# A change to a kernel

A Trainium2 kernel in raw Bass. Each change is traced through the code before it is run; then its result is given, and at the end why.

## The inputs

From the reference program:

~~~python
D_MODEL = 1024
BATCH = 1
SEQ = 256
DEPTH = 2
HEAD_DIM = 64
HEADS_A = 8
HEADS_B = 8
HEADS_C = 8
WIDTH = HEADS_A * HEAD_DIM
N_BRANCH = 3
ROPE_DIM = HEAD_DIM // 4
ROPE_THETA = 500000.0
MOBA_BLOCK = 256
MOBA_TOPK = 3
MOBA_Q_CHUNK = 32
IDX_HEADS = 8
IDX_DIM = 64
DSA_TOPK_MAX = 256
Q_BLOCK = 128
RMS_EPS = 1e-6
SECTION_SIZES = (
    WIDTH, WIDTH, WIDTH, WIDTH,
    WIDTH, WIDTH, WIDTH, WIDTH,
    WIDTH, WIDTH, WIDTH, WIDTH,
    IDX_HEADS * IDX_DIM, IDX_DIM, IDX_HEADS,
    HEADS_C,
    N_BRANCH * D_MODEL,
)
D_IN = sum(SECTION_SIZES)
SPLIT_POINTS = tuple(int(v) for v in np.cumsum(SECTION_SIZES)[:-1])
GRID_W = 64
CTX_LEN = 256
N_FOURIER_GROUPS = 4
FOURIER_GROUP_DIM = D_MODEL // 8
FOURIER_WIDTH = N_FOURIER_GROUPS * FOURIER_GROUP_DIM
N_SGU_HEADS = 4
SGU_HEAD_DIM = D_MODEL // 8
SGU_WIDTH = N_SGU_HEADS * SGU_HEAD_DIM
CHUNK = 128
EVEN_IN_WIDTH = FOURIER_WIDTH + 2 * SGU_WIDTH
EVEN_OUT_WIDTH = FOURIER_WIDTH + SGU_WIDTH
NA_HEADS = 16
def setup_inputs(seed=0):
    out = dict(first_inputs(seed))
    for name, value in second_inputs(seed + 1).items():
        if name != "x":
            out[name + "_2"] = value
    return out
def setup_inputs(seed=0):
    import zlib
    import numpy as np
    out = dict(_drawn_inputs(seed))
    spreads = {}
    factors = {'norm_gain': 3.842,
     'even_b_s_2': 3.418,
     'odd_q_g_2': 8.0,
     'odd_k_g_2': 8.0,
     'odd_rpb_2': 38.052,
     'ffn_conv_b_2': 8.0}
    for name, (base, spread) in spreads.items():
        noise = np.random.default_rng([zlib.crc32(name.encode()), seed]).standard_normal(out[name].shape)
        drawn = base * np.exp(spread * noise) if base else spread * noise
        out[name] = __import__('jax').numpy.asarray(drawn.astype(out[name].dtype))
    for name, factor in factors.items():
        out[name] = (out[name] * factor).astype(out[name].dtype)
    return out
~~~

## The kernel

This version passes the check below. Parts that the changes do not touch are left out, as marked.

~~~python
from contextlib import ExitStack
import numpy as np
import concourse.bass as bass
from concourse import mybir
F32 = mybir.dt.float32
F32R = mybir.dt.float32r
ALU = mybir.AluOpType
ACT = mybir.ActivationFunctionType
AX = mybir.AxisListType
P = 128
D = 1024
KC = D // P
SEQ = 256
CTX = 256
DEPTH = 2
HD = 64
WIDTH = 512
Q_IDX0 = 12 * WIDTH
K_IDX0 = Q_IDX0 + 512
W_IDX0 = K_IDX0 + HD
MERGE0 = W_IDX0 + 16
D_FF = 2816
FC = D_FF // P
EPS = 1e-6
SCALE = HD ** -0.5
NEG = -1.0e30
FILL = -3.0e38
TAKEN = -3.4e38
TOPK = 64
DMA_SCRATCH = 16 * 1024
SBUF_BYTES = 224 * 1024
SLOTS = 4
UNIT = 2048
BANKS = 3
ADA_COL = 256
SUM_COL = 384
ADA_UNITS = 24
PACK = 12
S_AT = 2 * (PACK - 1)
AHEAD = 2
ROWS = {}
# ... lines 42 to 46 left out
VROWS = 384
assert _n <= VROWS
def constants():
# ... lines 50 to 91 left out
    t["window"] = np.ascontiguousarray(np.tile(win, (2, 4))[:, ::-1])
    return t
class Steps:
    def __init__(self, known=None):
        self.known = known or {}
        self.names = {}
        self.count = {"start": 0, "layer": 0, "end": 0}
        self.part = "start"
        self.layer = 0
    def step(self, *names):
        self.count[self.part] += 1
        for name in names:
            self.names[(self.part, name)] = self.count[self.part]
        return 1
    def again(self):
        self.count["layer"] = 0
    def total(self, part):
        return self.known.get(part, 0)
    def value(self, part, n):
        per = self.total("layer")
        if part == "start":
            return per + n
        if part == "layer":
            if self.part == "layer":
                return self.layer * per + (per + self.total("start") + n)
            return per + self.total("start") + (DEPTH - 1) * per + n
        return per + self.total("start") + DEPTH * per + n
    def latest(self, *names):
        if self.part == "end":
            return max(self.at(x.lstrip("<"), before=x[0] == "<") for x in names)
        n = [self.known.get(("layer", x.lstrip("<")), 0) - (self.total("layer") if x[0] == "<" else 0) for x in names]
        return self.layer * self.total("layer") + (self.total("layer") + self.total("start") + max(n))
    def at(self, name, before=False):
        if before and self.part == "layer":
            return self.layer * self.total("layer") + (self.total("start") + self.known.get(("layer", name), 0))
        for part in (self.part, "layer", "start"):
            if (part, name) in self.known and not (before and part == "end"):
                return self.value(part, self.known[(part, name)])
        assert not self.known, name
        return 1
    def last(self):
        return self.value(self.part, self.count[self.part])
    def learned(self):
        return {**self.names, **self.count}
SETS = {"a": 0, "b": 1, "c": 0}
UNSCALED = ("qi", "qa", "ka", "va", "vb", "qb", "kb")
def layer_units():
    units = [("qi", 0), ("qi", 1)]
    for s in ("qa", "ka", "va", "vb", "qb", "kb", "ga", "gb", "qc", "kc", "vc", "gc"):
        units += [(s, i) for i in range(2)]
    for n in range(2):
        for half in range(2):
            units += [("gate", n * 4 + half * 2), ("gate", n * 4 + half * 2 + 1), ("branch", n * 2 + half)]
    units += [("gate", i) for i in range(8, 12)] + [("branch", 4), ("branch", 5)]
    units += [("out", i) for i in range(4)]
    return units
BATCHES = [(x, qt, hg) for x in "iabc" for qt in range(2) for hg in range(2)]
def layer_order():
    order, ada = [], [0]
    def ada_unit(n=1):
        for _ in range(n):
            order.append(("ada", ada[0]))
            ada[0] += 1
    for n, (kind, i) in enumerate(layer_units()):
        order.append(("unit", kind, i))
        k = (n - 6) // 2
        if n % 2 == 0 and 4 <= k < len(BATCHES) and BATCHES[k][1]:
            order.append(("turn", k, 1))
        if n % 2 == 0:
            ada_unit()
        if n == 2 * PACK - 1:
            order.append(("ada turn", 0))
        if n == 0:
            order.append(("sumsq",))
        if n == 4:
            order.append(("h", 1))
        if n in (7, 8):
            order.append(("h low", n - 7))
        k = (n - 4) // 2
        if n >= 4 and n % 2 == 0:
            if k < len(BATCHES):
                order.append(("scores", k))
            if 4 <= k - 1 < len(BATCHES):
                order.append(("values", k - 1))
        if n >= 5 and n % 2 == 1:
            if 4 <= k - 1 < len(BATCHES):
                order.append(("o low", k - 1))
            if 4 <= k < len(BATCHES):
                order.append(("turn", k, 0))
        if n == 1:
            order += [("spread",), ("small",), ("rope", "qi")]
        if n == 2:
            order += [("h", 0), ("small turn",), ("rope", "ki")]
        if n == 3:
            order.append(("csum",))
        if n in (3, 5):
            order.append(("rope", {3: "qa", 5: "ka"}[n]))
        if n in (11, 13):
            order.append(("rope", {11: "qb", 13: "kb"}[n]))
        if 6 <= n <= 9:
            order.append(("topk", 0, n - 6))
        if 14 <= n <= 17:
            order.append(("topk", 1, n - 14))
        if n in (42, 43):
            order += [("merged", 2 * (n - 42)), ("merged", 2 * (n - 42) + 1)]
        if n >= 44:
            order.append(("x gain", n - 44))
# ... lines 199 to 206 left out
ORDER = layer_order()
UNITS = [(kind, i) for what, *rest in ORDER if what == "unit" for kind, i in [rest]]
assert len(UNITS) % SLOTS == 0
JOBS = {}
# ... lines 211 to 217 left out
JOB_AT = {n: job for job, n in JOBS.items()}
NORM = {"eo": "01", "down0": "10", "wo": "11"}
SUMS_INSIDE = {("eo", 0, 1): ("01", 0), ("down0", KC + 4, 1): ("10", 0)}
def by_pool(tag, s, c):
    return c % 2 == 1 if (tag, s) in (("01", 1), ("10", 1), ("11", 0)) else True
def end_order():
    order = [("ctx turn", b) for b in range(4)] + [("final sums",)]
# ... lines 225 to 227 left out
    def units(kind, n):
        for i in range(n):
            order.append(("unit", kind, i))
    def part(kind, i, s, *chunks):
        order.append(("part", kind, i, s))
        order.extend((what, NORM[kind], c, s) for c in chunks for what in ("squares", "sums"))
    def chunks(tag, s, first, last):
        order.extend(("chunk", tag, s, c) for c in range(first, last))
    def norm(tag, s):
        order.append(("norm sum", tag, s))
        order.append(("norm spread", tag, s))
        chunks(tag, s, 0, KC)
# ... lines 240 to 317 left out
    for kind in ("nk", "nv"):
# ... lines 319 to 339 left out
END = end_order()
END_UNITS = list(dict.fromkeys((rest[0], rest[1]) for what, *rest in END if what in ("unit", "part")))
END_U = {name: u for u, name in enumerate(END_UNITS)}
def end_jobs(kind, i=0):
    return 1 if kind in ("nq", "up1", "down0", "down1") or kind == "wo" and i < 3 else 2
END_JOBS = {}
# ... lines 346 to 351 left out
END_JOB_AT = {n: job for job, n in END_JOBS.items()}
def end_evacuator(kind, j):
    if kind in ("f", "u", "vs", "nq", "nk", "nv"):
        return "act"
    return "dve"
def evacuator(kind):
    return "dve" if kind in ("branch", "out", "ga", "gb", "gc") else "act"
def mod_col(part):
    return part * KC
def program(nc, ins, out, known):
    with ExitStack() as ctx:
        at = [DMA_SCRATCH]
        def sb(name, shape, dt=F32, offset=None):
            size = 4 * int(np.prod(shape[1:]))
            if offset is None:
                offset = at[0]
                at[0] += (size + 31) // 32 * 32
            return nc.alloc_sbuf_tensor_at(name, shape, dt, offset=offset)
        def bank(name, shape):
            return ctx.enter_context(nc.psum_tensor(name, shape, F32))
        def sem(name):
            return ctx.enter_context(nc.semaphore(name))
# ... lines 374 to 397 left out
        qk = [sb(f"qk{s}", [P, 8, SEQ]) for s in range(2)]
# ... lines 399 to 409 left out
        gates = [t[:, :, :].rearrange("p (a b) t -> p a b t", a=2)[:, i, :, :] for t in (scaled, probs[0]) for i in range(2)]
        rope = sb("rope", [P, 2, SEQ])
# ... lines 412 to 432 left out
        token_rstd1 = sb("token_rstd1", [P, 2])
# ... lines 434 to 449 left out
        at[0] = base
# ... lines 451 to 509 left out
        bank_g = [banks_g[:, i, :] for i in range(BANKS)]
# ... lines 511 to 514 left out
        pe_steps, act_steps, dve_steps, pool_steps = (sem(f"{n}_steps") for n in ("pe", "act", "dve", "pool"))
# ... lines 516 to 529 left out
        pe_, act_, dve_, pool_ = (Steps(known.get(n)) for n in ("pe", "act", "dve", "pool"))
        every = (pe_, act_, dve_, pool_)
        def enter(part, layer=0):
            for s in every:
                s.part, s.layer = part, layer
        def loaded(u, layer):
            return layer * (16 * len(UNITS) // SLOTS) + 16 * (u // SLOTS + 1)
        def streams(kind_or_n):
            return 1 if kind_or_n in ("nq", "wo", "up1", "down1") else 2
        end_value, so_far = [], [16 * DEPTH * len(UNITS) // SLOTS] * SLOTS
        for u, (kind, i) in enumerate(END_UNITS):
            so_far[u % SLOTS] += 32 if kind in ("up0", "up1") else 16
            end_value.append(so_far[u % SLOTS])
        def size(kind):
            return FC // 2 * P if kind in ("down0", "down1") else UNIT
        x_streams = (x_t, c_t)
        def ctx_bank(b):
            return [bank_s[:, 0:2, :], bank_s[:, 2:4, :], bank_t[:, :, :].rearrange("p (j t) n -> p j (t n)", j=2),
                    bank_g[2].rearrange("p (j t) -> p j t", j=2)][b]
        END_LOADS = 4
        def backwards(t):
            dims = [list(d) for d in t.ap]
            n = dims[-1][1]
            return bass.AP(t.tensor, t.offset + n - 1, dims[:-1] + [[-1, n]])
        def conv_col(ly, tap, i):
            n = ROWS["conv_b"] + ly * FC + i if tap == 3 else ROWS["conv_w"] + (ly * 3 + tap) * FC + i
            return vec[:, n:n + 1]
        def spread_bank(c):
            return [bank_s[:, 0:2, :].rearrange("p a k -> p (a k)"), bank_s[:, 2:4, :].rearrange("p a k -> p (a k)"),
                    bank_t[:, :, :].rearrange("p a b -> p (a b)"), bank_o][c % 4]
        def near_banks(b):
            return bank_s[:, :, :].rearrange("p (e a) k -> p e (a k)", e=2) if b % 2 == 0 else banks_g[:, 1:3, :]
        block = ctx.enter_context(nc.Block())
        CONSTS = 6
# ... lines 564 to 572 left out
                def columns(c0, n):
                    return w_in_l[:, :, c0:c0 + n]
# ... lines 575 to 645 left out
        def _(pe):
# ... lines 647 to 659 left out
            def sum_squares(layer):
                pe.wait_ge(dve_steps, dve_.at("gated15", before=True))
                pe.wait_ge(x_squared, layer * 3 + 3)
                for t in range(2):
                    for j in range(2):
                        last = nc.tensor.matmul(bank_o[:, SUM_COL + t:SUM_COL + t + 1],
                                                qk[0][:, j, t * P:t * P + P], ones[:, 0:1],
                                                start=j == 0, stop=j == 1)
                last.then_inc(pe_steps, pe_.step("sumsq"))
# ... lines 669 to 866 left out
            def lanes(t):
                return t[:, :].rearrange("p (a b) -> p a b", a=4)
            def bank_empty(k):
                if k < BANKS:
                    n = len(JOBS) - BANKS + k
                    if evacuator(JOB_AT[n][0]) == "dve":
                        pe.wait_ge(dve_steps, dve_.at(f"empty{n}", before=True))
                    else:
                        pe.wait_ge(act_steps, act_.at(f"empty{n}", before=True))
                elif end_evacuator(*END_JOB_AT[k - BANKS][::2]) == "dve":
                    pe.wait_ge(dve_steps, dve_.at(f"empty{k - BANKS}"))
                else:
                    pe.wait_ge(act_steps, act_.at(f"empty{k - BANKS}"))
            def products(to, wh, wl, ah, al, c, m0, s_, kcs):
                for n, (w, a) in enumerate(((wl, ah), (wh, al), (wh, ah))):
                    mm = nc.tensor.matmul(to, w[:, c, m0:m0 + P], a[:, c, s_ * SEQ:s_ * SEQ + SEQ],
                                          start=c == 0 and n == 0, stop=c == kcs - 1 and n == 2)
                return mm
# ... lines 885 to 897 left out
            def norm_sum(tag, s_):
                pe.wait_ge(dve_steps, dve_.at(f"added{tag}{s_} {KC - 1}"))
                if tag == "11":
                    pe.wait_ge(act_steps, act_.at("near turned15 1"))
                for t in (2 * s_, 2 * s_ + 1):
                    mm = nc.tensor.matmul(bank_m[:, t:t + 1], h2[:, 0, t * P:t * P + P], ones[:, 0:1],
                                          start=True, stop=True)
                mm.then_inc(pe_steps, pe_.step(f"sumsq{tag}{s_}"))
            def norm_spread(tag, s_):
                pe.wait_ge(dve_steps, dve_.at(f"token rstd{tag}{s_}"))
                for t in (2 * s_, 2 * s_ + 1):
                    mm = nc.tensor.matmul(bank_t[:, t, :], token_rstd[:, t:t + 1].to_broadcast([P, P]), ident[:, :],
                                          start=True, stop=True)
                mm.then_inc(pe_steps, pe_.step(f"spread{tag}{s_}"))
            def halves(u):
                return (t[:, u % SLOTS, :].rearrange("p (c n) -> p c n", c=KC) for t in (w_hi, w_lo))
# ... lines 914 to 949 left out
            for what, *arg in END:
# ... lines 951 to 1020 left out
                elif what == "unit":
# ... lines 1022 to 1059 left out
                    for j in range(end_jobs(kind, i)):
# ... lines 1061 to 1075 left out
                        else:
                            chunks = 1 if nt == 512 or down else 2 // end_jobs(kind, i)
                            for m, s_ in [(m, s_) for m in range(chunks) for s_ in range(n_s)]:
                                m0 = (j * chunks + m) * P
                                to = gb[:, (m + s_) * SEQ:(m + s_ + 1) * SEQ]
                                for c in range(kcs):
                                    if a_ready and j == 0 and m == 0 and s_ == int(kind == "nk"):
                                        pe.wait_ge(dve_steps, dve_.at(a_ready[c]))
                                    for n, (w, a) in enumerate(((wl, ah), (wh, al), (wh, ah))):
                                        last = nc.tensor.matmul(to, w[:, c, m0:m0 + P],
                                                                a[:, c, s_ * SEQ:s_ * SEQ + SEQ],
                                                                start=c == 0 and n == 0,
                                                                stop=c == kcs - 1 and n == 2)
                        last.then_inc(pe_steps, pe_.step(f"job{k}", f"unit{u}"))
                elif what == "ctx":
                    pe.wait_ge(ctx_loaded, 16)
# ... lines 1092 to 1155 left out
                elif what == "qk spread":
                    x, half = arg
                    nt = SEQ if x == "q" else 512
                    pe.wait_ge(dve_steps, dve_.at(f"rstd{x}"))
                    for c in range(4 * half, 4 * half + 4):
                        r = slice(32 * (c % 4), 32 * (c % 4) + 32)
# ... lines 1162 to 1168 left out
                elif what == "near turn":
                    b, = arg
                    pe.wait_ge(act_steps, act_.at(f"near exp{b}"))
                    for hf in range(2):
                        if b:
                            pe.wait_ge(act_steps, act_.at(f"near turned{b - 1} {hf}"))
                        for kt in range(2):
                            for e in range(2):
                                dst = bank_t[:, 2 * kt + e, :] if hf == 0 else lanes(bank_m)[:, 2 * kt + e, :]
                                t0 = (2 * hf + kt) * P
                                last = nc.tensor.transpose(dst, near_p[b % 3][:, e, t0:t0 + P], ident[:, :])
                        last.then_inc(pe_steps, pe_.step(f"near turn{b} {hf}"))
                elif what == "near values":
                    b, = arg
# ... lines 1183 to 1198 left out
                elif what == "finish":
                    pe.wait_ge(dve_steps, dve_.at(f"empty{len(END_JOBS) - 1}"))
                    for b in range(4):
                        t, c4 = divmod(b, 2)
# ... lines 1203 to 1209 left out
        def _(act):
            enter("start")
            act.sem_inc(act_steps, act_.total("layer") or 1)
            act.dma_start(rope[:, :, :], ins["rope"]).then_inc(consts_loaded, 16)
            act.dma_start(causal[:, :, :], ins["causal"]).then_inc(consts_loaded, 16)
            act.dma_start(upto[:, :, :], ins["upto"]).then_inc(consts_loaded, 16)
# ... lines 1216 to 1222 left out
            def squares(i):
                nc.scalar.activation(qk[0][:, 2 * i:2 * i + 2, :], x_t[:, 2 * i:2 * i + 2, :], ACT.Square
                                     ).then_inc(act_steps, act_.step(f"squares{i}"))
# ... lines 1226 to 1240 left out
            cc = vec[:, ROWS["c"]:ROWS["c"] + 16].rearrange("p (s c) -> p s c", s=2)
            nc.scalar.activation(s_f[:, :, :], cc, ACT.Tanh, scale=0.5).then_inc(act_steps, act_.step("s tanh"))
            for i in range(4):
                act.wait_ge(dve_start, i + 1)
                squares(i)
            act.wait_ge(pool_steps, pool_.at("s cols"))
            act.wait_ge(dve_start, 5)
            for s in range(2):
                nc.scalar.activation(s_cols[:, :, S_AT + s], s_f[:, s, :], ACT.Copy, scale=0.5
                                     ).then_inc(act_steps, act_.step("s cols"))
            for layer in range(DEPTH):
                enter("layer", layer)
                act_.again()
                def high(u):
                    if u < AHEAD:
                        act.wait_ge(raw_loaded[u % SLOTS], loaded(u, layer + 1))
                    else:
                        act.wait_ge(raw_loaded[u % SLOTS], loaded(u, layer))
                    act.wait_ge(pe_steps, pe_.at(f"unit{(u - SLOTS) % len(UNITS)}", before=AHEAD <= u < SLOTS))
                    nc.scalar.activation(w_hi[:, u % SLOTS, :], raw[:, u % SLOTS, :], ACT.Copy
                                         ).then_inc(act_steps, act_.step(f"hi{u}"))
                u = 0
                for what, *arg in ORDER:
                    if what == "unit":
                        kind, i = arg
                        if u + AHEAD < len(UNITS):
                            high(u + AHEAD)
                        for j in range(2 if kind == "branch" else 1):
                            k = JOBS[(kind, i, j)]
                            gb = bank_g[k % BANKS][:, :].rearrange("p (m t) -> p m t", m=2)
                            if kind == "qi":
                                dst = qk[1][:, 2 * i:2 * i + 2, :]
                            elif kind[0] == "q" or kind[0] == "k":
                                if i == 0 and kind in ("qb", "qc"):
                                    act.wait_ge(pe_steps, pe_.at("scores3" if kind == "qb" else "scores7"))
                                c = (0 if kind[0] == "q" else 4) + 2 * i
                                dst = qk[SETS[kind[1]]][:, c:c + 2, :]
                            elif kind[0] == "v":
                                dst = v[SETS[kind[1]]][:, :, i * 256:i * 256 + 256]
                            elif kind == "gate":
                                if i == 0:
                                    act.wait_ge(dve_steps, dve_.at("rope kb"))
                                if 2 <= i < 10:
                                    act.wait_ge(dve_steps, dve_.at(f"empty{JOBS[('branch', (i - 2) // 2, i % 2)]}"))
                                dst = gates[i - 8 if i >= 10 else i % 2]
                            elif kind[0] == "g":
                                if kind == "gc" and i == 0:
                                    act.wait_ge(dve_steps, dve_.at("gated7"))
                                dst = g[SETS[kind[1]]][:, 2 * i:2 * i + 2, :]
                            else:
                                continue
                            act.wait_ge(pe_steps, pe_.at(f"job{k}"))
                            if kind[0] == "g":
                                nc.scalar.activation(dst, gb, ACT.Tanh, scale=0.5).then_inc(
                                    act_steps, act_.step(f"tanh{k}", f"empty{k}"))
                            elif kind in UNSCALED and kind[0] == "v":
                                if kind == "va" and i == 0:
                                    act.wait_ge(dve_steps, dve_.at("token rstd"))
                                for t in range(2):
                                    nc.scalar.activation(dst[:, t, :], gb[:, t, :], ACT.Copy,
                                                         scale=token_rstd1[:, t:t + 1]
                                                         ).then_inc(act_steps, act_.step(f"empty{k}"))
                            else:
                                nc.scalar.activation(dst, gb, ACT.Copy).then_inc(act_steps, act_.step(f"empty{k}"))
                        u += 1
                    elif what == "ada":
                        i, = arg
                        act.wait_ge(pe_steps, pe_.at(f"ada{i}"))
                        dst = ada_row[:, :]
                        if i % PACK == 0:
                            act.wait_ge(pe_steps, pe_.at(f"ada turn{1 - i // PACK}", before=i == 0))
                            dst = ada_sum[:, :]
                        elif i != 1:
                            act.wait_ge(pool_steps, pool_.at(f"ada sum{i - 1 - (i % PACK == 1)}"))
                        k = JOBS[("ada", i, 0)]
                        nc.scalar.activation(dst, bank_g[k % BANKS][:, 0:256], ACT.Copy
                                             ).then_inc(act_steps, act_.step(f"empty{k}", f"ada row{i}"))
                    elif what == "squares":
                        i, = arg
                        act.wait_ge(dve_steps, dve_.at(f"empty{JOBS[('out', i, 0)]}"))
                        squares(i)
                        if i >= 2:
                            high(i - 2)
                    elif what == "x gain":
                        i, = arg
                        act.wait_ge(dve_steps, dve_.at(f"empty{JOBS[('out', i, 0)]}"))
                        if layer == DEPTH - 1 and i >= 2:
                            act.wait_ge(x_squared, 2 * i + 4)
# ... lines 1329 to 1336 left out
                    elif what == "ctx prep" and layer == DEPTH - 1:
# ... lines 1338 to 1348 left out
                        else:
                            t = i - 2
                            act.wait_ge(ctx_ready, 6)
                            nc.scalar.activation(c_n[:, t, :], c_in[:, t, :], ACT.Copy,
                                                 scale=token_rstd[:, 2 + t:3 + t]).then_inc(ctx_ready, 1)
                    elif what == "sumsq":
                        act.wait_ge(pe_steps, pe_.at("sumsq"))
                        nc.scalar.activation(token_root1[:, :], bank_o[:, SUM_COL:SUM_COL + 2], ACT.Sqrt,
                                             scale=1.0 / D, bias=eps[:, 0:1]).then_inc(act_steps, act_.step("root"))
                        act.wait_ge(small_loaded, layer * 16 + 16)
                        act.wait_ge(pe_steps, pe_.at("small", before=True))
# ... lines 1360 to 1362 left out
                    elif what == "spread":
                        act.wait_ge(pe_steps, pe_.at("spread"))
                        nc.scalar.activation(rstd_b[:, :], bank_o[:, 0:SEQ], ACT.Copy
                                             ).then_inc(act_steps, act_.step("rstd b"))
                    elif what == "h":
                        half, = arg
                        c = slice(4 * half, 4 * half + 4)
                        act.wait_ge(dve_steps, dve_.at(f"h{4 * half + 3}"))
                        if half == 0:
                            act.wait_ge(pe_steps, pe_.at(f"unit{len(UNITS) - 1}", before=True))
                        nc.scalar.activation(h_hi[:, c, :], h[:, c, :], ACT.Copy
                                             ).then_inc(act_steps, act_.step(f"h hi{half}"))
# ... lines 1375 to 1379 left out
                    elif what == "small turn":
                        act.wait_ge(pe_steps, pe_.at("small turn"))
                        nc.scalar.activation(ki[:, :], bank_m[:, 0:SEQ], ACT.Copy
                                             ).then_inc(act_steps, act_.step("ki"))
# ... lines 1384 to 1413 left out
                    elif what == "turn":
                        k, kt = arg
                        act.wait_ge(pe_steps, pe_.at(f"turn{k} {kt}"))
                        nc.scalar.activation(probs_t[:, kt, :, :], bank_t[:, :, :], ACT.Copy
                                             ).then_inc(act_steps, act_.step(f"turned{k} {kt}"))
# ... lines 1419 to 1425 left out
                    elif what == "merged":
                        q, = arg
                        if q == 0:
                            act.wait_ge(pe_steps, pe_.at(f"job{JOBS[('gate', 11, 0)]}"))
                        c = slice(2 * q, 2 * q + 2)
                        act.wait_ge(dve_steps, dve_.at(f"empty{JOBS[('branch', 4 + q // 2, q % 2)]}"))
                        nc.scalar.activation(h_hi[:, c, :], h[:, c, :], ACT.Copy, scale=0.5
                                             ).then_inc(act_steps, act_.step(f"merged hi{q}"))
            enter("end")
            def high(u):
                n = size(END_UNITS[u][0])
                act.wait_ge(raw_loaded[u % SLOTS], end_value[u])
                act.wait_ge(pe_steps, pe_.at(f"unit{len(UNITS) - SLOTS + u if u < SLOTS else u - SLOTS}",
                                             before=u < SLOTS))
                nc.scalar.activation(w_hi[:, u % SLOTS, 0:n], raw[:, u % SLOTS, 0:n], ACT.Copy
                                     ).then_inc(act_steps, act_.step(f"hi{u}"))
            def load_bias(n):
                qt, h4 = divmod(n, 4)
                for r in range(2):
                    src = bass.AP(ins["rpb"].tensor, ((2 * qt + r) * 16 + 4 * h4) * 4 * 31, [[1, 64], [31, 16], [1, 64]])
                    act.dma_start(bias[n % 3][64 * r:64 * r + 64, :, :].rearrange("p h (i k) -> p (h i) k", i=4),
                                  src).then_inc(bias_loaded[n % 3], 16)
            def silu(ly, i):
                act.wait_ge(dve_steps, dve_.at(f"conv{ly} {i}"))
                n = SEQ * streams(f"up{ly}")
                nc.scalar.activation(conv[:, i % 2, 0:n], conv[:, i % 2, 0:n], ACT.Silu
                                     ).then_inc(act_steps, act_.step(f"silu{ly} {i}"))
            def hidden_high(ly, i):
                act.wait_ge(dve_steps, dve_.at(f"hidden{ly} {i}"))
                if i == FC // 2:
                    act.wait_ge(pe_steps, pe_.at(f"job{END_JOBS[(f'down{ly}', KC - 1, 0)]}"))
                n = SEQ * streams(f"up{ly}")
                nc.scalar.activation(f_hi[:, i % (FC // 2), 0:n], hidden[:, i % 2, 0:n], ACT.Copy
                                     ).then_inc(act_steps, act_.step(f"f hi{ly} {i}"))
            for what, *arg in END:
                if what in ("ahead", "ahead hi"):
                    high(END_U[tuple(arg)])
                elif what == "part" and arg[0] == "vs":
                    kind, i, j = arg
                    k = END_JOBS[(kind, i, j)]
                    act.wait_ge(pe_steps, pe_.at(f"job{k}"))
                    nc.scalar.activation(v_s[:, 2 * j:2 * j + 2, i * 256:i * 256 + 256],
                                         bank_g[k % BANKS].rearrange("p (t n) -> p t n", t=2), ACT.Gelu_apprx_tanh
                                         ).then_inc(act_steps, act_.step(f"empty{k}"))
                elif what == "ctx h":
                    c, = arg
                    act.wait_ge(pe_steps, pe_.at(f"ctx turn{c // 2}"))
                    nc.scalar.activation(h2[:, c, SEQ:2 * SEQ], ctx_bank(c // 2)[:, c % 2, :], ACT.Identity,
                                         scale=m_gain[:, c, 1:2], bias=mod[:, 0, mod_col(0) + c, 1:2]
# ... lines 1475 to 1644 left out
                elif what == "near exp":
                    b, = arg
                    if b == 0:
                        act.wait_ge(pe_steps, pe_.at(f"job{END_JOBS[('nv', 3, 1)]}"))
                        load_bias(2)
                    if b >= 2 and b % 2 == 0 and b // 2 + 2 < 8:
# ... lines 1651 to 1653 left out
                    if b >= 3:
                        act.wait_ge(pe_steps, pe_.at(f"near turn{b - 3} 1"))
                    for e in range(2):
                        nc.scalar.activation(near_p[b % 3][:, e, :], near_banks(b)[:, e, :], ACT.Exp,
                                             bias=near_max[:, b % 2, e:e + 1], accum_out=near_sum[:, b % 2, e:e + 1]
                                             ).then_inc(act_steps, act_.step(f"near exp{b}"))
                elif what == "near turn":
                    b, = arg
                    for hf in range(2):
                        act.wait_ge(pe_steps, pe_.at(f"near turn{b} {hf}"))
                        src = bank_t[:, :, :] if hf == 0 else bank_m[:, :].rearrange("p (a b) -> p a b", a=4)
                        nc.scalar.activation(near_pt[:, b % 2, 2 * hf:2 * hf + 2, :, :].rearrange(
# ... lines 1666 to 1689 left out
        def _(pool):
# ... lines 1691 to 1698 left out
            for layer in range(DEPTH):
# ... lines 1700 to 1702 left out
                for what, *arg in ORDER:
# ... lines 1704 to 1719 left out
                    else:
                        pool.wait_ge(act_steps, act_.at(f"empty{JOBS[(x, 1, 0)]}"))
                    pool.wait_ge(dve_steps, dve_.at(before))
                    nc.gpsimd.tensor_tensor(scaled[:, 0:n, :], src, rope_r[:, 0:1, :].to_broadcast([P, n, SEQ]), ALU.mult
# ... lines 1724 to 1726 left out
            for what, *arg in END:
# ... lines 1728 to 1735 left out
                if what == "norm spread":
                    pool.wait_ge(act_steps, act_.at(f"rstd{arg[0]}{arg[1]}"))
                if what == "chunk" and by_pool(*arg):
                    tag, s_, c = arg
# ... lines 1740 to 1743 left out
        def _(dve):
# ... lines 1745 to 1748 left out
            def add_squares(i, n):
                if i > 1:
                    dve.wait_ge(x_squared, n)
                to = qk[0][:, 0:2, :]
                nc.vector.tensor_tensor(to, to, qk[0][:, 2 * i:2 * i + 2, :], ALU.add).then_inc(x_squared, 1)
            def x_low(c, gains):
                dve.wait_ge(act_steps, act_.at(f"x hi{c}"))
                nc.vector.scalar_tensor_tensor(o_lo[:, c, :], x_t[:, c, :], gains[:, c:c + 1],
                                               o_hi[:, c, :].bitcast(F32), ALU.mult, ALU.subtract
                                               ).then_inc(x_gained, 1)
            def first_low(u):
                dve.wait_ge(act_steps, act_.at(f"hi{u}"))
                nc.vector.tensor_tensor(w_lo[:, u % SLOTS, :], raw[:, u % SLOTS, :],
                                        w_hi[:, u % SLOTS, :].bitcast(F32), ALU.subtract).then_inc(first_lo, 1)
# ... lines 1763 to 1765 left out
            for b in range(4):
# ... lines 1767 to 1771 left out
                if b == 0:
                    first_low(0)
            dve.wait_ge(act_steps, act_.at("s tanh"))
            cc = vec[:, ROWS["c"]:ROWS["c"] + 16].rearrange("p (s c) -> p s c", s=2)
            nc.vector.scalar_tensor_tensor(s_f[:, :, :], s_f[:, :, :], 1.0, cc, ALU.add, ALU.mult
# ... lines 1777 to 1783 left out
            for layer in range(DEPTH):
                enter("layer", layer)
                dve_.again()
                def low(u):
                    dve.wait_ge(act_steps, act_.at(f"hi{u}"))
                    nc.vector.tensor_tensor(w_lo[:, u % SLOTS, :], raw[:, u % SLOTS, :],
                                            w_hi[:, u % SLOTS, :].bitcast(F32), ALU.subtract
                                            ).then_inc(dve_steps, dve_.step(f"lo{u}"))
# ... lines 1792 to 1796 left out
                nc.vector.tensor_copy(ada_bias[:, :], vec[:, layer * 48 + ROWS["ada_b"]:layer * 48 + ROWS["ada_b"] + 48]
                                      ).then_inc(dve_steps, dve_.step("ada bias"))
                nc.vector.tensor_copy(fbias_now[:, :], fbias[:, layer:layer + 1, :]
                                      ).then_inc(dve_steps, dve_.step("fbias"))
                def normalize(k):
                    nk = P * (BATCHES[k][1] + 1)
                    dve.wait_ge(act_steps, act_.at(f"exp{k}"))
                    own()
                    nc.vector.reciprocal(rowinv[:, :], rowsum[:, k % 2, :]).then_inc(dve_steps, dve_.step("rowinv"))
                    own()
                    pb = probs[k % 2][:, :, 0:nk]
                    nc.vector.tensor_tensor(pb, pb, rowinv[:, :].rearrange("p (s o) -> p s o", o=1).to_broadcast(
                        [P, 4, nk]), ALU.mult).then_inc(dve_steps, dve_.step(f"probs{k}"))
                u = 0
                pending = None
                for what, *arg in ORDER:
                    if what == "unit":
                        kind, i = arg
                        if pending is not None:
                            normalize(pending)
                            pending = None
                        if u + AHEAD < len(UNITS):
                            low(u + AHEAD)
                        for j in range(2 if kind == "branch" else 1):
                            k = JOBS[(kind, i, j)]
                            if evacuator(kind) != "dve":
                                continue
                            gb = bank_g[k % BANKS][:, :].rearrange("p (m t) -> p m t", m=2)
                            dve.wait_ge(pe_steps, pe_.at(f"job{k}"))
                            if kind == "branch":
                                n, half = divmod(i, 2)
                                gt = gates[2 + j if i == 5 else j]
                                dve.wait_ge(act_steps, act_.at(f"empty{JOBS[('gate', 2 * i + j, 0)]}"))
                                c = 4 * half + 2 * j
                                own()
                                dst = branch_y[:, :, :] if n else h[:, c:c + 2, :]
                                nc.vector.scalar_tensor_tensor(dst, gt, 1.0, gb, ALU.add, ALU.mult).then_inc(
                                    dve_steps, dve_.step("y", *([] if n else [f"empty{k}"])))
                                if n:
                                    own()
                                    nc.vector.tensor_tensor(h[:, c:c + 2, :], h[:, c:c + 2, :], branch_y[:, :, :],
# ... lines 1838 to 1842 left out
                            else:
                                gg = g[SETS[kind[1]]][:, 2 * i:2 * i + 2, :]
                                dve.wait_ge(act_steps, act_.at(f"tanh{k}"))
                                nc.vector.scalar_tensor_tensor(gg, gg, 1.0, gb, ALU.add, ALU.mult).then_inc(
                                    dve_steps, dve_.step(f"empty{k}"))
# ... lines 1848 to 1874 left out
                    elif what == "sumsq":
                        dve.wait_ge(act_steps, act_.at("root"))
                        nc.vector.reciprocal(token_rstd1[:, :], token_root1[:, :]).then_inc(
                            dve_steps, dve_.step("token rstd"))
                        dve.wait_ge(act_steps, act_.at("small hi"))
                        nc.vector.tensor_tensor(w_small_lo[:, :, :], w_small[:, :, :], w_small_hi[:, :, :].bitcast(F32),
                                                ALU.subtract).then_inc(dve_steps, dve_.step("small lo"))
                    elif what == "spread":
                        dve.wait_ge(act_steps, act_.at("rstd b"))
                        nc.vector.tensor_tensor(rope_r[:, :, :], rope[:, :, :],
                                                rstd_b[:, :].rearrange("p (o t) -> p o t", o=1).to_broadcast([P, 2, SEQ]),
                                                ALU.mult).then_inc(dve_steps, dve_.step("rope r"))
                    elif what == "h":
                        half, = arg
# ... lines 1889 to 1899 left out
                    elif what == "small turn":
                        dve.wait_ge(pe_steps, pe_.at("small turn"))
                        wf = bank_o[:, 0:32].rearrange("p (t n) -> p t n", t=2)
                        for t in range(2):
# ... lines 1904 to 1923 left out
                    elif what == "rope":
# ... lines 1925 to 1931 left out
                        else:
                            dve.wait_ge(act_steps, act_.at(f"empty{JOBS[(x, 1, 0)]}"))
                        own()
                        plain()
# ... lines 1936 to 1943 left out
                        nc.vector.tensor_tensor(buf, turned[:, 0:n, :], scaled[:, 0:n, :], ALU.add
                                                ).then_inc(dve_steps, dve_.step("rope " + x))
                    elif what == "scores":
                        k, = arg
# ... lines 1948 to 2048 left out
            def low(u):
                n = size(END_UNITS[u][0])
                dve.wait_ge(act_steps, act_.at(f"hi{u}"))
                nc.vector.tensor_tensor(w_lo[:, u % SLOTS, 0:n], raw[:, u % SLOTS, 0:n],
                                        w_hi[:, u % SLOTS, 0:n].bitcast(F32), ALU.subtract
                                        ).then_inc(dve_steps, dve_.step(f"lo{u}"))
            def multiply(ly, i):
                n = SEQ * streams(f"up{ly}")
                job = END_JOBS[(f"up{ly}", i, 1 if ly == 0 else 0)]
                vb = bank_g[job % BANKS][:, 0:512] if ly == 0 else bank_g[job % BANKS][:, SEQ:2 * SEQ]
                dve.wait_ge(act_steps, act_.at(f"silu{ly} {i}"))
                dve.wait_ge(pe_steps, pe_.at(f"job{job}"))
                own()
                nc.vector.tensor_tensor(hidden[:, i % 2, 0:n], conv[:, i % 2, 0:n], vb, ALU.mult).then_inc(
                    dve_steps, dve_.step(f"hidden{ly} {i}", f"empty{job}"))
            def hidden_low(ly, i):
                n = SEQ * streams(f"up{ly}")
                dve.wait_ge(act_steps, act_.at(f"f hi{ly} {i}"))
                nc.vector.tensor_tensor(f_lo[:, i % (FC // 2), 0:n], hidden[:, i % 2, 0:n],
                                        f_hi[:, i % (FC // 2), 0:n].bitcast(F32), ALU.subtract
                                        ).then_inc(dve_steps, dve_.step(f"f lo{ly} {i}"))
# ... lines 2070 to 2082 left out
            def near_reciprocal(b):
                dve.wait_ge(act_steps, act_.at(f"near exp{b}"))
                nc.vector.reciprocal(near_inv[:, b % 4, :], near_sum[:, b % 2, :]).then_inc(
                    dve_steps, dve_.step(f"near inv{b}"))
# ... lines 2087 to 2311 left out
def vectors(inputs):
    parts = [inputs["norm_gain"], inputs["final_gain"], inputs["norm1_g_2"], inputs["norm2_g_2"],
             inputs["ffn_conv_w_2"], inputs["ffn_conv_b_2"], inputs["c_2"], inputs["c_ctx_2"],
             inputs["odd_q_g_2"], inputs["odd_q_g_2"], inputs["odd_k_g_2"], inputs["odd_k_g_2"],
             np.zeros(6 * P, np.float32), inputs["ada_b_2"]]
    flat = np.concatenate([np.asarray(a).reshape(-1) for a in parts])
    return np.concatenate([flat, np.zeros(VROWS * P - flat.size, np.float32)]).reshape(VROWS, P)
def kernel(**inputs):
# ... lines 2320 to 2332 left out
    def build(known):
        nc = bacc.Bacc("TRN2", target_bir_lowering=False, num_devices=1)
        ins = {n: nc.dram_tensor(n, a.shape, mybir.dt.from_np(a.dtype), kind="ExternalInput").ap()
               for n, a in arrays.items()}
        out = nc.dram_tensor("out", (1, SEQ, D), F32, kind="ExternalOutput").ap()
        return nc, program(nc, ins, out, known)
# ... lines 2339 to 2344 left out
~~~

## The check

Each version is built for the chip and then run in the instruction-level simulator with its race detector on. The run must end, and the outputs must be finite and agree with the reference within bounds. A version can fail by a data race, a semaphore race, a deadlock, NaN or inf, wrong values, a read of memory that it has not written, or a refusal by the build. The simulator fills memory that was never written with NaN and refuses most reads of bytes that still belong to an earlier tile.

## Change 1, to the kernel above

~~~diff
--- before.py
+++ after.py
@@ -134,6 +134,7 @@
     def learned(self):
         return {**self.names, **self.count}
 SETS = {"a": 0, "b": 1, "c": 0}
+LATE = ("qc", 0)
 UNSCALED = ("qi", "qa", "ka", "va", "vb", "qb", "kb")
 def layer_units():
     units = [("qi", 0), ("qi", 1)]
@@ -155,8 +156,8 @@
     for n, (kind, i) in enumerate(layer_units()):
         order.append(("unit", kind, i))
         k = (n - 6) // 2
-        if n % 2 == 0 and 4 <= k < len(BATCHES) and BATCHES[k][1]:
-            order.append(("turn", k, 1))
+        if n % 2 == 0 and 4 <= k < len(BATCHES):
+            order.append(("turn", k, 0))
         if n % 2 == 0:
             ada_unit()
         if n == 2 * PACK - 1:
@@ -169,15 +170,17 @@
             order.append(("h low", n - 7))
         k = (n - 4) // 2
         if n >= 4 and n % 2 == 0:
+            if 4 <= k - 1 < len(BATCHES) and BATCHES[k - 1][1]:
+                order.append(("turn", k - 1, 1))
             if k < len(BATCHES):
                 order.append(("scores", k))
             if 4 <= k - 1 < len(BATCHES):
                 order.append(("values", k - 1))
+        if (kind, i) == LATE:
+            order.append(("late",))
         if n >= 5 and n % 2 == 1:
             if 4 <= k - 1 < len(BATCHES):
                 order.append(("o low", k - 1))
-            if 4 <= k < len(BATCHES):
-                order.append(("turn", k, 0))
         if n == 1:
             order += [("spread",), ("small",), ("rope", "qi")]
         if n == 2:
@@ -1259,50 +1262,55 @@
                     act.wait_ge(pe_steps, pe_.at(f"unit{(u - SLOTS) % len(UNITS)}", before=AHEAD <= u < SLOTS))
                     nc.scalar.activation(w_hi[:, u % SLOTS, :], raw[:, u % SLOTS, :], ACT.Copy
                                          ).then_inc(act_steps, act_.step(f"hi{u}"))
+                def evacuate(kind, i):
+                    for j in range(2 if kind == "branch" else 1):
+                        k = JOBS[(kind, i, j)]
+                        gb = bank_g[k % BANKS][:, :].rearrange("p (m t) -> p m t", m=2)
+                        if kind == "qi":
+                            dst = qk[1][:, 2 * i:2 * i + 2, :]
+                        elif kind[0] == "q" or kind[0] == "k":
+                            if i == 0 and kind in ("qb", "qc"):
+                                act.wait_ge(pe_steps, pe_.at("scores3" if kind == "qb" else "scores7"))
+                            c = (0 if kind[0] == "q" else 4) + 2 * i
+                            dst = qk[SETS[kind[1]]][:, c:c + 2, :]
+                        elif kind[0] == "v":
+                            dst = v[SETS[kind[1]]][:, :, i * 256:i * 256 + 256]
+                        elif kind == "gate":
+                            if i == 0:
+                                act.wait_ge(dve_steps, dve_.at("rope kb"))
+                            if 2 <= i < 10:
+                                act.wait_ge(dve_steps, dve_.at(f"empty{JOBS[('branch', (i - 2) // 2, i % 2)]}"))
+                            dst = gates[i - 8 if i >= 10 else i % 2]
+                        elif kind[0] == "g":
+                            if kind == "gc" and i == 0:
+                                act.wait_ge(dve_steps, dve_.at("gated7"))
+                            dst = g[SETS[kind[1]]][:, 2 * i:2 * i + 2, :]
+                        else:
+                            continue
+                        act.wait_ge(pe_steps, pe_.at(f"job{k}"))
+                        if kind[0] == "g":
+                            nc.scalar.activation(dst, gb, ACT.Tanh, scale=0.5).then_inc(
+                                act_steps, act_.step(f"tanh{k}", f"empty{k}"))
+                        elif kind in UNSCALED and kind[0] == "v":
+                            if kind == "va" and i == 0:
+                                act.wait_ge(dve_steps, dve_.at("token rstd"))
+                            for t in range(2):
+                                nc.scalar.activation(dst[:, t, :], gb[:, t, :], ACT.Copy,
+                                                     scale=token_rstd1[:, t:t + 1]
+                                                     ).then_inc(act_steps, act_.step(f"empty{k}"))
+                        else:
+                            nc.scalar.activation(dst, gb, ACT.Copy).then_inc(act_steps, act_.step(f"empty{k}"))
                 u = 0
                 for what, *arg in ORDER:
                     if what == "unit":
                         kind, i = arg
                         if u + AHEAD < len(UNITS):
                             high(u + AHEAD)
-                        for j in range(2 if kind == "branch" else 1):
-                            k = JOBS[(kind, i, j)]
-                            gb = bank_g[k % BANKS][:, :].rearrange("p (m t) -> p m t", m=2)
-                            if kind == "qi":
-                                dst = qk[1][:, 2 * i:2 * i + 2, :]
-                            elif kind[0] == "q" or kind[0] == "k":
-                                if i == 0 and kind in ("qb", "qc"):
-                                    act.wait_ge(pe_steps, pe_.at("scores3" if kind == "qb" else "scores7"))
-                                c = (0 if kind[0] == "q" else 4) + 2 * i
-                                dst = qk[SETS[kind[1]]][:, c:c + 2, :]
-                            elif kind[0] == "v":
-                                dst = v[SETS[kind[1]]][:, :, i * 256:i * 256 + 256]
-                            elif kind == "gate":
-                                if i == 0:
-                                    act.wait_ge(dve_steps, dve_.at("rope kb"))
-                                if 2 <= i < 10:
-                                    act.wait_ge(dve_steps, dve_.at(f"empty{JOBS[('branch', (i - 2) // 2, i % 2)]}"))
-                                dst = gates[i - 8 if i >= 10 else i % 2]
-                            elif kind[0] == "g":
-                                if kind == "gc" and i == 0:
-                                    act.wait_ge(dve_steps, dve_.at("gated7"))
-                                dst = g[SETS[kind[1]]][:, 2 * i:2 * i + 2, :]
-                            else:
-                                continue
-                            act.wait_ge(pe_steps, pe_.at(f"job{k}"))
-                            if kind[0] == "g":
-                                nc.scalar.activation(dst, gb, ACT.Tanh, scale=0.5).then_inc(
-                                    act_steps, act_.step(f"tanh{k}", f"empty{k}"))
-                            elif kind in UNSCALED and kind[0] == "v":
-                                if kind == "va" and i == 0:
-                                    act.wait_ge(dve_steps, dve_.at("token rstd"))
-                                for t in range(2):
-                                    nc.scalar.activation(dst[:, t, :], gb[:, t, :], ACT.Copy,
-                                                         scale=token_rstd1[:, t:t + 1]
-                                                         ).then_inc(act_steps, act_.step(f"empty{k}"))
-                            else:
-                                nc.scalar.activation(dst, gb, ACT.Copy).then_inc(act_steps, act_.step(f"empty{k}"))
+                        if (kind, i) != LATE:
+                            evacuate(kind, i)
                         u += 1
+                    elif what == "late":
+                        evacuate(*LATE)
                     elif what == "ada":
                         i, = arg
                         act.wait_ge(pe_steps, pe_.at(f"ada{i}"))
@@ -1812,11 +1820,11 @@
                 for what, *arg in ORDER:
                     if what == "unit":
                         kind, i = arg
+                        if u + AHEAD < len(UNITS):
+                            low(u + AHEAD)
                         if pending is not None:
                             normalize(pending)
                             pending = None
-                        if u + AHEAD < len(UNITS):
-                            low(u + AHEAD)
                         for j in range(2 if kind == "branch" else 1):
                             k = JOBS[(kind, i, j)]
                             if evacuator(kind) != "dve":
~~~

### Trace

1. The hunks, in order.
 - `LATE = ("qc", 0)` is a new module name.
 - `layer_order`: `("turn", k, 0)` moves from odd n=2k+5 to even n=2k+6, right after the unit. `("turn", k-1, 1)` moves from just after the unit to just before `scores`. `("late",)` is added. These touch bank_t, `probs_t`, `probs`, and pe_steps and act_steps.
 - ScalarE: the evacuation body becomes `evacuate(kind, i)`; ("qc", 0) is skipped at its unit and run at "late". It touches bank_g, `qk[0][:, 0:2]` and act_steps.
 - VectorE: `low(u + AHEAD)` goes ahead of `normalize(pending)`. It touches `w_lo`, `rowinv`, `probs` and dve_steps.

2. Positions by hand. Units: 10 is qb0, 12 kb0, 18 qc0, 19 qc1, 20 kc0, 24 gc0, 26 gate0, 28 branch0, 40 gate10. `scores` k is at n=2k+4 and `values` k at n=2k+6.
 - First trip, k=4: scores4 at 12; the old turn was at 13; now `turn 4 0` is at 14. `BATCHES[4][1]` is 0, so there is no second turn.
 - Middle, k=6: scores6 at 16; at n=18 the order is unit, turn 6 0, ada 9, turn 6 1, scores7, values6, late.
 - Last, k=15: n=36 gives (36-6)//2=15 for turn 0 and k-1=15 for turn 1, then values15.
 Each batch 4 to 15 gets the same set of turns as before, in the same relative order.

3. Does each turn precede its `values`? For k=6 the second turn stands before `values` 6 in the same trip; for k=4 only turn 0 is needed and it is at n=14 before values4. The order is kept on every engine that handles these items, since those all walk ORDER.

4. Can `probs_t` be overwritten while `values` k-1 still reads it? The copy is guarded only by `act.wait_ge(pe_steps, pe_.at(f"turn{k} {kt}"))`. `values` k-1 is at n=2k+4, both turns of k at n=2k+6, later on TensorE. The Trainium skill's TensorE page states that matmuls start and end in program order, and transposes are matmuls there. The turn's increment therefore implies that `values` k-1 has finished reading. Closed.

5. Is bank_t safe between turn 6 0 and turn 6 1? The TensorE lines for "turn" in a layer are left out. In the old order the two transposes stood with one unit between them; that unit's weight high part was issued two units earlier on ScalarE, so it could not have ordered the copy of turn 0, and the passing code needs its own wait. The names it can use are unchanged. For turn k 0 after turn k-1, `values` k-1 still lies between them.

6. Does a wait on turned6 0 close a cycle? ScalarE at n=18 with the old body would wait `pe_.at("scores7")` inside unit qc0, before reaching turned6 0. TensorE reaches scores7 only after turn 6 1, which needs turned6 0. That would be a cycle. The new line `if (kind, i) != LATE:` takes the wait away from there, and `evacuate(*LATE)` comes after scores7 and values6 in ORDER. ScalarE then runs turned6 0, ada 9, turned6 1, exp7, its `values` 6 item, then qc0. TensorE can reach scores7 without qc0. Closed.

7. Do other evacuations hide the same cycle? qb0 waits "scores3" at n=10, where (10-6)//2=2 is below 4: no turn is there. gc0 at n=24 waits gated7, whose values7 is at n=20. gate0 at n=26 waits rope kb, from n=13. Later gates wait for branch jobs of earlier units, as gate 2 at n=29 for branch0 at n=28. Apart from qb0, whose scores3 follows its unit at n=10 with no turn between, none points at a later item.

8. Does the delayed qc0 starve the three banks? Jobs near it, taking one per unit and ada in ORDER (the JOBS lines are left out): gb0 k-3, ada8 k-2, gb1 k-1, qc0 k, ada9 k+1, qc1 k+2, kc0 k+3. ada9 needs job k-2, qc1 needs k-1, kc0 needs k. kc0 is at n=20, after late on ScalarE. No earlier item takes qc0's bank.

9. Are the `qk[0]` writes ordered after the reads by scores4 to scores7? qc0 still waits "scores7" inside `evacuate`. qc1, kc0 and kc1 have no such wait and lean on ScalarE's queue. late is the last ScalarE item of n=18 and qc1 is at n=19, so its guard still comes first. The readers, scores12 onward, are at n=28. The name `empty{k}` is still stepped once, at the new place, and both `step` and `at` derive values from emission order, so waits follow the move.

10. Can the early `low` overwrite `w_lo` in use, or block? `low` waits `hi{u}`, and `high` waits on TensorE's `unit{u-4}`, so the slot's reader is done. At n=19, low(21) waits for hi21, issued by ScalarE at unit 19 after late; late needs scores7 on TensorE, which does not need VectorE's unit-19 normalize. normalize(7) follows and feeds turn 7 0 at n=20. No cycle.

11. Does normalize lose an order? It keeps its wait on `exp{k}` and both `own()` calls; the first now also covers `low`. Does anyone use `lo` to stand for `probs`? The unit before the old turn used lo{2k+5}, issued two units earlier, ahead of that normalize, so it never did. Probs k is still issued at n=2k+5, one unit before the new turn.

12. Could `probs` be overwritten sooner? exp k+2 is at n=2k+8, after both turns of k at 2k+6. gates[2] and gates[3] alias `probs[0]`; gate10 writes at n=40, while the last even batch 14 turns at n=34. gate10 is on ScalarE after turned14 1, which waited for that transpose.

13. Does "late" disturb other engines? ScalarE handles it. UNITS filters on "unit". Items such as ("sumsq",) already have an empty argument. The TensorE and GpSimd dispatch lines are partly left out.

14. Forecast: the riskiest new access is the late qc0 write into `qk[0][:, 0:2]`, closed by the "scores7" wait and its place before qc1. The possible cycle at n=18 is undone by the same hunk. No fault was met in the printed lines; what remains is the left-out turn and dispatch code. A pass is expected.

Verdict before the run: it passes the check (chance of passing: 87 in 100).

### Result

The version passed the check. It also gave the right result on a Trainium2 chip.

## Why change 1 passed

A near version deadlocked:

~~~text
DeadlockException: Deadlock detected!
simulate(): machine quiescent with 29 timeline(s) still parked — deadlock:
  Core 0: PE waits for ACT, ACT waits for PE.
  Core 0: PE is stuck at I-2070 (Matmult, kernel.py:849): act_steps (Sem101) is 322 and must be >= 324. ACT I-15110 (Activation, kernel.py:1304) would add 1, but comes 1 instruction after I-15109, where ACT is stuck; 892 more instructions would add to it.
  Core 0: ACT is stuck at I-15109 (EventSemaphore, just before kernel.py:1304): pe_steps (Sem100) is 182 and must be >= 184. PE I-2073 (Matmult, kernel.py:849) would
~~~

From that version to this one (the hunks that bear on the fault; one other is left out):

~~~diff
--- before.py
+++ after.py
@@ -135,4 +135,5 @@
         return {**self.names, **self.count}
 SETS = {"a": 0, "b": 1, "c": 0}
+LATE = ("qc", 0)
 UNSCALED = ("qi", "qa", "ka", "va", "vb", "qb", "kb")
 def layer_units():
@@ -176,4 +177,6 @@
             if 4 <= k - 1 < len(BATCHES):
                 order.append(("values", k - 1))
+        if (kind, i) == LATE:
+            order.append(("late",))
         if n >= 5 and n % 2 == 1:
             if 4 <= k - 1 < len(BATCHES):
@@ -1266,42 +1307,9 @@
                         if u + AHEAD < len(UNITS):
                             high(u + AHEAD)
-                        for j in range(2 if kind == "branch" else 1):
-                            k = JOBS[(kind, i, j)]
-                            gb = bank_g[k % BANKS][:, :].rearrange("p (m t) -> p m t", m=2)
-                            if kind == "qi":
-                                dst = qk[1][:, 2 * i:2 * i + 2, :]
-                            elif kind[0] == "q" or kind[0] == "k":
-                                if i == 0 and kind in ("qb", "qc"):
-                                    act.wait_ge(pe_steps, pe_.at("scores3" if kind == "qb" else "scores7"))
-                                c = (0 if kind[0] == "q" else 4) + 2 * i
-                                dst = qk[SETS[kind[1]]][:, c:c + 2, :]
-                            elif kind[0] == "v":
-                                dst = v[SETS[kind[1]]][:, :, i * 256:i * 256 + 256]
-                            elif kind == "gate":
-                                if i == 0:
-                                    act.wait_ge(dve_steps, dve_.at("rope kb"))
-                                if 2 <= i < 10:
-                                    act.wait_ge(dve_steps, dve_.at(f"empty{JOBS[('branch', (i - 2) // 2, i % 2)]}"))
-                                dst = gates[i - 8 if i >= 10 else i % 2]
-                            elif kind[0] == "g":
-                                if kind == "gc" and i == 0:
-                                    act.wait_ge(dve_steps, dve_.at("gated7"))
-                                dst = g[SETS[kind[1]]][:, 2 * i:2 * i + 2, :]
-                            else:
-                                continue
-                            act.wait_ge(pe_steps, pe_.at(f"job{k}"))
-                            if kind[0] == "g":
-                                nc.scalar.activation(dst, gb, ACT.Tanh, scale=0.5).then_inc(
-                                    act_steps, act_.step(f"tanh{k}", f"empty{k}"))
-                            elif kind in UNSCALED and kind[0] == "v":
-                                if kind == "va" and i == 0:
-                                    act.wait_ge(dve_steps, dve_.at("token rstd"))
-                                for t in range(2):
-                                    nc.scalar.activation(dst[:, t, :], gb[:, t, :], ACT.Copy,
-                                                         scale=token_rstd1[:, t:t + 1]
-                                                         ).then_inc(act_steps, act_.step(f"empty{k}"))
-                            else:
-                                nc.scalar.activation(dst, gb, ACT.Copy).then_inc(act_steps, act_.step(f"empty{k}"))
+                        if (kind, i) != LATE:
+                            evacuate(kind, i)
                         u += 1
+                    elif what == "late":
+                        evacuate(*LATE)
                     elif what == "ada":
                         i, = arg
~~~

The weak place is n = 18. Both turns of batch 6 now follow that unit, and `scores` 7 follows them. Evacuating ("qc", 0) runs `pe_.at("scores7")` as a ScalarE wait, because it overwrites `qk[0]`. Had it stayed in the unit, ScalarE would wait for scores7 ahead of its copy of turn 6 0, while TensorE would need that copy before turn 6 1 and so before scores7.

In the hunks shown, the near version differs only in lacking this postponement, and its message fits. ACT is stuck just before its activation, with `pe_steps` at 182 and needing 184: likely turn 6 1 gives 183 (I-2070 to I-2073, four transposes) and scores7 gives 184. PE is stuck at I-2070 with `act_steps` at 322 and needing 324: likely the qc0 copy (I-15110) gives 323 and the copy of turn 6 0 gives 324. Each queue is in order, so neither moves.

`if (kind, i) != LATE:` skips the wait in the unit, and `("late",)` stands after `("scores", k)`, so scores7 no longer depends on qc0. The wait still guards the write, and qc1, kc0 and kc1 come later on ScalarE. In the original kernel turn 6 0 stood at n = 17, ahead of the qc0 wait. The rule comes from the code and the message: a wait must not precede, on its own in-order queue, work that its producer needs.

The trace in hindsight. The forecast was right. Step 6 decided it: it named the qc0 wait for scores7, the copy of turn 6 0 behind it and the line that lifts the cycle, which is what the near version's message shows.

Steps 5 and 6 rested on TensorE's left-out turn lines; the 324 that PE needs likely confirms the wait on the copy of turn 6 0. Step 8 rested on the left-out JOBS lines, and step 14 left the turn and dispatch code open. The pass settles these doubts for the simulator; the correct result on a chip was reported separately.

To carry over. When items in an order shared by several engines move past a unit, check every wait inside that unit for a producer that now stands after the moved items and needs them. If a write is postponed to break such a cycle, check that later writes relying on its wait still follow it on the same queue.
